# A change to a kernel

A Trainium2 kernel in raw Bass. Each change is traced through the code before it is run; then its result is given, and at the end why.

## The inputs

From the reference program:

~~~python
D_MODEL = 1024
BATCH = 1
SEQ = 256
DEPTH = 2
N_MIXERS = 2
N_RET = (DEPTH + 1) // 2
N_LRU = DEPTH // 2
RET_HEADS = D_MODEL // 256
RET_DK = 256
RET_DV = 2 * RET_DK
RET_QK_W = RET_HEADS * RET_DK
RET_V_W = RET_HEADS * RET_DV
RET_CHUNK = 128
ROPE_BASE = 10000.0
LRU_WIDTH = 1536
LRU_BLOCK = 256
LRU_BLOCKS = LRU_WIDTH // LRU_BLOCK
LRU_CONV = 4
LRU_C = 8.0
D_FF = ((8 * D_MODEL // 3 + 255) // 256) * 256
NORM_EPS = 1e-6
DEPTH_2 = 1
GRID_W = 64
CTX_LEN = 256
D_SSD = D_MODEL
SSD_HEADDIM = 64
SSD_HEADS = D_SSD // SSD_HEADDIM
SSD_GROUPS = 4
SSD_HEADS_PER_GROUP = SSD_HEADS // SSD_GROUPS
SSD_STATE = 128
CONV_W = 5
CHUNK = 128
CONV_DIM = D_SSD + 2 * SSD_GROUPS * SSD_STATE
D_FOURIER = D_MODEL // 2
FOURIER_GROUPS = 4
FOURIER_CH = D_FOURIER // FOURIER_GROUPS
D_MIX = D_SSD + D_FOURIER
D_PROJ = D_SSD + CONV_DIM + 2 * SSD_HEADS + D_FOURIER
N_EXPERT_GROUPS = 4
EXPERTS_PER_GROUP = 8
N_EXPERTS = N_EXPERT_GROUPS * EXPERTS_PER_GROUP
TOP_K_INNER = 2
def setup_inputs(seed=0):
    out = dict(first_inputs(seed))
    for name, value in second_inputs(seed + 1).items():
        if name != "x":
            out[name + "_2"] = value
    return out
def setup_inputs(seed=0):
    import zlib
    import numpy as np
    out = dict(_drawn_inputs(seed))
    spreads = {}
    factors = {'lru_gate_b': 14.461,
     'ctx_2': 4.232,
     'norm1_2': 2.885,
     'conv_b_2': 8.0,
     'd_skip_2': 200.0,
     'ssd_norm_2': 3.546,
     'b_rg_2': 21.957,
     'b_re_2': 18.345,
     'norm2_2': 3.251}
    for name, (base, spread) in spreads.items():
        noise = np.random.default_rng([zlib.crc32(name.encode()), seed]).standard_normal(out[name].shape)
        drawn = base * np.exp(spread * noise) if base else spread * noise
        out[name] = jnp.asarray(drawn.astype(out[name].dtype))
    for name, factor in factors.items():
        out[name] = (out[name] * factor).astype(out[name].dtype)
    return out
~~~

## The kernel

This version passes the check below. Parts that the changes do not touch are left out, as marked.

~~~python
from contextlib import ExitStack
import numpy as np
import concourse.bass as bass
from concourse import mybir
F32 = mybir.dt.float32
F32R = mybir.dt.float32r
I32 = mybir.dt.int32
ALU = mybir.AluOpType
ACT = mybir.ActivationFunctionType
AX_X = mybir.AxisListType.X
P = 128
T = 256
D = 1024
KD = D // P
EPS = 1e-6
HEADS, DK, DV = 4, 256, 512
KV = HEADS * DV // P
LW = 1536
KL = LW // P
LCONV = 4
LPAD = LCONV - 1
FF = 2816
KF = FF // P
SH, SP_, SG_, SN = 16, 64, 4, 128
KX, KB = D // P, SG_ * SN // P
CONV = 5
CPAD = CONV // 2
ND = 2 * SH
FG = 4
NG, NJ, FE = 4, 8, 512
NE = NG * NJ
KE = FE // P
CAP = 64
UNIT = 4096
BPU = UNIT // P
BPC = 8
CHUNK = BPC * P
SPLIT = 3
RING = 6
ROT = 6
STAT, MODB = 6, 7
STRIP = 32
# ... lines 43 to 51 left out
NVEC = _n
# ... lines 53 to 62 left out
DENSE = _n
DENSE_SLOTS = 5
SLOT = [u % DENSE_SLOTS for u in range(DENSE)]
# ... lines 66 to 76 stand in the diff
OUTER = ("ret_g", "ffn_in0", "lru_u", "ffn_in1")
CHUNK_UNIT = [(UNIT_AT[_name, _i * BPC // BPU], _i * BPC % BPU * P) for _name, (_f, _c) in CHUNK_AT.items()
# ... lines 79 to 81 left out
TILE, _seq = {}, []
def _tiles(name, n):
    _seq.extend((name, i) for i in range(n))
# ... lines 85 to 96 left out
_tiles("ret_out", 4)
# ... lines 98 to 102 left out
_tiles("lru_y", KL // 2)
# ... lines 104 to 107 left out
_tiles("ffn_in1", 2 * KF // 2)
_tiles("ffn_out1", 4)
# ... lines 110 to 115 left out
_tiles("ssd_dt", 1)
for _m in range(KB):
    _seq.append(("ssd_in", KX + KB + _m))
    if _m < TURN_LAG:
# ... lines 120 to 126 stand in the diff
    yield "cb", 0
# ... lines 128 to 135 left out
        yield "y", pair
# ... lines 137 to 144 stand in the diff
    ctx = ExitStack()
    with ctx:
# ... lines 147 to 150 left out
        def over(of, off, name, *dims):
            return nc.alloc_sbuf_tensor_at(name, [P, *dims], F32R, offset=base[of] + 4 * off)
        def sem(name):
            return ctx.enter_context(nc.semaphore(name))
        ps = ctx.enter_context(nc.psum_tensor("ps", [P, 8, 512], F32))
        base = {}
        ring = [sb(f"ring{s}", [P, UNIT]) for s in range(RING)]
        X = sb("X", [P, KD, T])
        ones = sb("ones", [P, P])
        ident = sb("ident", [P, P])
        upper = sb("upper", [P, P])
        iota = sb("iota", [P, CAP])
        vec = sb("vec", [P, NVEC])
        cst = sb("cst", [P, 2560])
        lnb = sb("lnb", [P, T])
        rstd = sb("rstd", [P, T])
        mod = sb("mod", [P, 6 * KD, 2])
        coef = sb("coef", [P, 3, KD])
        csil = sb("csil", [P, KD, STRIP])
        act2 = sb("act2", [P, 2, 512])
        small = sb("small", [P, 640])
        rounds = sb("rounds", [P, 1], I32)
        a_lat = sb("a_lat", [ND, T])
        wdt = sb("wdt", [P, KD, ND])
        HM = sb("HM", [P, 2 * KD, T])
        SQ = sb("SQ", [P, KD, T])
        work = sb("work", [P, 13888])
        H, M = HM[:, 0:KD, :], HM[:, KD:2 * KD, :]
# ... lines 179 to 181 left out
        def cut(v, *dims):
            if len(dims) == 1:
                return v
            if len(dims) == 2:
                return v.rearrange("p (a b) -> p a b", b=dims[1])
            return v.rearrange("p (a b c) -> p a b c", b=dims[1], c=dims[2])
        def at(off, *dims, of=None):
            return cut((work if of is None else of)[:, off:off + int(np.prod(dims))], *dims)
        def col(name, i=0, n=1, rows=P):
            return vec[0:rows, VOFF[name][0] + i:VOFF[name][0] + i + n]
# ... lines 192 to 203 left out
        w_at = [("ring5", 0), ("ring5", 2 * CHUNK), ("HM", 0)]
# ... lines 205 to 214 stand in the diff
        lr_tail = at(12324, KL - KD, T)
# ... lines 216 to 224 left out
        xs_lat, b_lat, c_lat = at(1560, KX, T), at(3608, KB, T), at(4632, KB, T)
        xs_tok, b_tok = at(5656, 4, D), at(9752, 2, KB * P)
        mix = at(10776, KX + FG, T)
# ... lines 228 to 240 left out
        ccs = cst[:, 0:256]
# ... lines 242 to 250 stand in the diff
        rt = at(704, 24, 64)
        S2, SGb, SGt = over("work", 2240, "S2", 2, 2, T), at(3264, 2, 2, T), over("work", 4288, "SGt", 2, T)
        xg = at(7504, 2, KD, T)
        gs, hs, hT = at(4800, FE), at(5312, FE), at(6848, KE, P)
        yp_hi, yp_lo = over("work", 5824, "yp_hi", D), over("HM", 0, "yp_lo", D)
# ... lines 256 to 259 left out
        slot_used = [sem(f"slot_used{i}") for i in range(RING)]
# ... lines 261 to 267 stand in the diff
            "th_ready", "lsq_arg", "lsq_ready", "go_ready", "mod_full", "mod_ready", "conv_ready", "wt_ready",
# ... lines 269 to 272 left out
        def bank(t):
            return ps[:, t % ROT, :]
        def await_room(pe, t):
            if t >= ROT:
                pe.wait_ge(bank_read[t % ROT], t // ROT)
        def await_full(eng, t):
            eng.wait_ge(bank_full[t % ROT], t // ROT + 1)
        def await_read(eng, t):
            eng.wait_ge(bank_read[t % ROT], t // ROT + 1)
        def chunks_by(name, j):
            first, count = CHUNK_AT[name]
# ... lines 284 to 290 stand in the diff
            return min(upto, first + count) if name == "lru_y" else upto
# ... lines 292 to 296 left out
                    eng.wait_ge(first_in[j], 16)
# ... lines 298 to 304 stand in the diff
                await_read(eng, TILE[f"ffn_in{i}", KF - 1])
            elif kind == "ret":
                eng.wait_ge(s["rope_done"], 2 * HEADS)
            elif kind == "lru":
                eng.wait_ge(s["pool_ready"], KL)
# ... lines 310 to 313 left out
        def _(sp):
# ... lines 315 to 327 left out
            def load_expert(n, unit):
                i = EXPERT_SLOT[n]
                sp.dma_start(ring[i][:, :], a["experts"][bass.ds(unit, 1)].rearrange("u p n -> (u p) n")).then_inc(
                    slot_full[i], 16)
            def expert_rest(done):
                with sp.Fori(0, EXPERT_UNITS // RING - 1) as b:
                    for n in range(RING):
# ... lines 335 to 343 stand in the diff
            sp.wait_ge(s["route_ready"], 1)
            n_rounds = sp.value_load(rounds[0:1, 0:1], min_val=1, max_val=T // CAP)
            with sp.If(n_rounds > 1):
                with sp.Fori(1, n_rounds) as r:
                    for n in range(RING):
                        early = 1 if n >= RING - 2 else 0
# ... lines 350 to 356 stand in the diff
        def _(pool):
            for j in range(4):
                pool.wait_ge(first_in[j], 16)
            pool.dma_start(cst[:, :], a["ret_cst"]).then_inc(s["ld_ret"], 16)
# ... lines 361 to 365 left out
            def settle(x):
                x.then_inc(s["pool_step"], 1)
                steps[0] += 1
                pool.wait_ge(s["pool_step"], steps[0])
# ... lines 370 to 386 left out
            await_read(pool, TILE["ffn_out1", 3])
# ... lines 388 to 394 stand in the diff
                if h >= 4:
                    await_full(pool, TILE["y", h // 2 - 2])
# ... lines 397 to 404 stand in the diff
            def weights(name, i):
                u = UNIT_AT[name, i]
                await_unit(pe, u)
                if u:
                    left.append(slot_used[SLOT[u - 1]])
                return ring[SLOT[u]]
            def mm(o, l, r, start, stop, inc=None):
                i = pe.matmul(o, l, r, start=start, stop=stop)
                if left:
                    assert inc is None
                    i.then_inc(left.pop(), 1)
                elif inc is not None:
                    i.then_inc(inc, 1)
# ... lines 418 to 434 left out
            def chunk_begin(n):
                pe.wait_ge(s["w_lo_ready"], n + 1)
                chunk_end()
                behind[0] = True
            def chunk_end():
                if behind[0]:
                    left.append(s["chunk_used"])
                behind[0] = False
# ... lines 443 to 497 left out
            def norm_sums(squares):
                for j in range(4):
                    squares(j)
                    for c in (2 * j, 2 * j + 1):
                        mm(ps[:, STAT, 0:T], ones[:, :], SQ[:, c, :], c == 0, c == KD - 1,
                           s["stats_full"] if c == KD - 1 else None)
            def squares_of_input(i):
                return lambda j: pe.wait_ge(s["sq_ready"], 4 * i + j + 1)
# ... lines 506 to 521 left out
            def turned(t, srcs, last=True):
                for n, src in enumerate(srcs):
                    i = pe.transpose(bank(t)[:, n * P:(n + 1) * P], src, ident[:, :])
                i.then_inc(bank_full[t % ROT], 1)
# ... lines 526 to 678 left out
                gemm("ssd_z", "ssd_z", 2, KD, lambda c: hcat[:, c, T:2 * T], first_block=2 * j * KD, first_tile=j)
# ... lines 680 to 692 left out
            i.then_inc(bank_full[t % ROT], 1)
            dft_tokens(0)
            dft_tokens(1)
# ... lines 696 to 701 stand in the diff
# ... lines 702 to 723 left out
            for kind, i in head_order():
# ... lines 725 to 737 left out
                else:
# ... lines 739 to 746 left out
                    for part in range(6):
                        for h in (2 * i, 2 * i + 1):
# ... lines 749 to 758 left out
                            mm(bank(t)[rows, cols], x, y, part == 0, part == 5,
# ... lines 760 to 797 stand in the diff
            mm(bank(t)[:, 0:NE], upper[:, :], msk[:, 0, :], True, True)
            mm(bank(t)[:, NE:2 * NE], ones[:, :], msk[:, 0, :], True, False)
# ... lines 800 to 808 stand in the diff
# ... lines 809 to 814 left out
            def gather(tp, half, first):
                for c in range(4 * half, 4 * half + 4):
                    o = ps[:, first + c % 4 // 2, c % 2 * T:(c % 2 + 1) * T]
                    for tau in range(2):
                        for n, x in enumerate((t_hi, t_lo)):
                            i = pe.matmul(o, x[:, tau, c * P:(c + 1) * P], S2[:, tp, tau, :], start=tau + n == 0,
# ... lines 821 to 830 stand in the diff
                    for n in range(4):
                        pair, tp, par = turns * 4 + n, n // 2, n % 2
# ... lines 833 to 837 left out
                        for up in range(2):
                            if up:
                                pe.wait_ge(s["yp_ready"], pair + 1)
                                pe.wait_ge(s["ylo_ready"], pair + 1)
# ... lines 842 to 849 stand in the diff
                                       w[e][:, c * FE:(c + 1) * FE], c == 0, c == KD - 1,
                                       s["gu_full"] if e == 1 and c == KD - 1 else None)
                        pe.wait_ge(s["sc_free"], turns * 20 + (5 * n + 5))
# ... lines 853 to 856 left out
                        pe.wait_ge(s["sel_ready"], turns * 2 + (tp + 2))
                        gather(1 - tp, par, 2)
                        pe.wait_ge(s["hs_ready"], pair + 1)
                        for c in range(KE):
# ... lines 861 to 868 stand in the diff
                                for e in range(2):
                                    lo = c * D + half * 512
# ... lines 871 to 878 left out
        def _(act):
            steps = [0]
            def fn(o, i, f, inc=None, **kw):
                x = act.activation(o, i, f, **kw)
                if inc is not None:
                    x.then_inc(inc, 1)
                return x
            def settle(x):
                x.then_inc(s["act_step"], 1)
                steps[0] += 1
                act.wait_ge(s["act_step"], steps[0])
            def read(t, o, f=ACT.Copy, cols=512, **kw):
                await_full(act, t)
                fn(o, bank(t)[:, 0:cols], f, bank_read[t % ROT], **kw)
            def pairs(v, j):
                return v[:, 2 * j:2 * j + 2, :].rearrange("p a b -> p (a b)")
            def squares(src, ready):
                for j in range(4):
                    ready(j)
                    fn(pairs(SQ, j), pairs(src, j), ACT.Square, s["sq_ready"])
            def inv_rms(n):
                act.wait_ge(s["stats_full"], n + 1)
                if n and n != 9:
                    await_norm(act, n - 1)
                settle(fn(lnb[:, :], ps[:, STAT, 0:T], ACT.Ln, scale=1.0 / D, bias=col("eps")))
                fn(rstd_of(n), lnb[:, :], ACT.Exp, s["rstd_ready"], scale=-0.5)
            def modulated(k, dst, gain, shift):
                for c in range(KD):
                    act.wait_ge(s["scaled_ready"], KD * k + c + 1)
                    fn(dst(c), dst(c), ACT.Identity, s["h_ready"], scale=gain(c), bias=shift(c))
# ... lines 909 to 943 left out
            def weights_hi(upto):
                for n in range(chunk[0], upto):
# ... lines 946 to 948 left out
# ... lines 949 to 955 stand in the diff
                for c in range(KD):
                    act.wait_ge(s["h_ready"], KD * i + c + 1)
# ... lines 958 to 1108 left out
            def y_square(j):
                act.wait_ge(s["y_ready"], 2 * j + 2)
                fn(ysq[j], pairs(xs_lat, j), ACT.Square, s["sq_ready"])
            def dft_in(g):
                read(TILE["dft", 3 * g], zz[:, g % 2, :])
# ... lines 1114 to 1120 stand in the diff
            dft_in(1)
# ... lines 1122 to 1131 left out
            dft_tokens(3)
# ... lines 1133 to 1138 stand in the diff
            for h in range(SH):
                t = TILE["row", h]
                await_full(act, t)
# ... lines 1142 to 1157 left out
                fn(dm, dm, ACT.Exp, s["dec_ready"], scale=-1.0 if h % 2 == 0 else 1.0)
# ... lines 1159 to 1186 stand in the diff
                    for n in range(4):
                        pair, tp, par = turns * 4 + n, n // 2, n % 2
# ... lines 1189 to 1193 left out
                        act.wait_ge(s["y_full"], pair + 1)
# ... lines 1195 to 1201 stand in the diff
            def settle(x):
                x.then_inc(s["dve_step"], 1)
                steps[0] += 1
                dve.wait_ge(s["dve_step"], steps[0])
            def tt(o, x, y, op, inc=None):
                i = dve.tensor_tensor(out=o, in0=x, in1=y, op=op)
                if inc is not None:
                    i.then_inc(inc, 1)
                return i
            def ts(o, x, s1, op0, s2=None, op1=None, inc=None):
                i = dve.tensor_scalar(o, x, s1, s2, op0, op1) if op1 is not None else dve.tensor_scalar(o, x, s1, None, op0)
                if inc is not None:
                    i.then_inc(inc, 1)
                return i
            def stt(o, x, sc, y, op0, op1, inc=None):
                i = dve.scalar_tensor_tensor(out=o, in0=x, scalar=sc, in1=y, op0=op0, op1=op1)
                if inc is not None:
                    i.then_inc(inc, 1)
                return i
# ... lines 1221 to 1406 left out
            dve.wait_ge(s["rstd_ready"], 8)
            for j in range(4):
                scaled_output(j)
                residual(3, j)
# ... lines 1411 to 1418 stand in the diff
            normed(9, lambda c: X[:, c, :], lambda c: hcat[:, c, T:2 * T])
# ... lines 1420 to 1465 left out
            t = TILE["dt_tok", 0]
# ... lines 1467 to 1472 stand in the diff
# ... lines 1473 to 1501 left out
            def clamped(h):
                t = TILE["row", h]
                await_full(dve, t)
                if h >= 4:
                    await_full(dve, TILE["y", h // 2 - 2])
                dm = decm[:, h % 4, :]
                for j in range(2):
                    mid = T - j * P
# ... lines 1510 to 1515 stand in the diff
# ... lines 1516 to 1525 left out
                if h % 2 == 0 and h >= 4:
# ... lines 1527 to 1555 stand in the diff
            def reduce(o, x, op):
                return dve.tensor_reduce(o, x, AX_X, op)
# ... lines 1558 to 1603 left out
            await_full(dve, t)
            dve.wait_ge(s["msk_ready"], 1)
            settle(stt(pos1[:, :, :], cut(bank(t)[:, 0:2 * NE], 2, NE), 1.0, msk[:, :, :], ADD, MUL))
# ... lines 1607 to 1640 stand in the diff
# ... lines 1641 to 1658 left out
                dve.wait_ge(s["moe_init"], r + 2)
            scatter_add(n_rounds * (5 * NE // 2), 0)
            dve.wait_ge(s["sc_free"], n_rounds * (5 * NE // 2) + 6)
# ... lines 1662 to 1668 stand in the diff
        x = np.concatenate([x, np.zeros((P, n * UNIT - x.shape[1]), x.dtype)], 1)
    return x.reshape(P, n, UNIT).transpose(1, 0, 2)
# ... lines 1671 to 1676 left out
def _outer_blocks(w, tiles=None):
# ... lines 1678 to 1681 left out
    first = x[:, :BPC].transpose(0, 2, 1, 3)
    return _units(np.concatenate([first.reshape(P, -1), x[:, BPC:].reshape(P, -1)], 1))
def _mix_blocks(w):
    kt, mt = w.shape[0] // P, w.shape[1] // P
    x = w.reshape(kt, P, mt, P).transpose(1, 0, 2, 3)
    return _units(np.concatenate([x[:, KX:].reshape(P, -1), x[:, :KX].transpose(0, 2, 1, 3).reshape(P, -1)], 1))
def _rows(w):
    return w.reshape(-1, P, w.shape[1]).transpose(1, 0, 2)
def _cols(x):
# ... lines 1691 to 1709 left out
    for tau in range(2):
# ... lines 1711 to 1722 left out
    wr = one["ret_w_in"][0]
    lo = 2 * HEADS * DK
# ... lines 1725 to 1755 left out
    vec = np.zeros((P, NVEC), np.float32)
# ... lines 1757 to 1782 left out
    wroute = np.concatenate([one["w_rg_2"][0], one["w_re_2"][0].transpose(1, 0, 2).reshape(D, NE)], 1)
# ... lines 1784 to 1798 left out
~~~

## The check

Each version is built for the chip and then run in the instruction-level simulator with its race detector on. The run must end, and the outputs must be finite and agree with the reference within bounds. A version can fail by a data race, a semaphore race, a deadlock, NaN or inf, wrong values, a read of memory that it has not written, or a refusal by the build. The simulator fills memory that was never written with NaN and refuses most reads of bytes that still belong to an earlier tile.

## Change 1, to the kernel above

~~~diff
--- before.py
+++ after.py
@@ -66,11 +66,12 @@
 TURN = [SLOT[:u].count(SLOT[u]) for u in range(DENSE)]
 DENSE_USES = [SLOT.count(i) for i in range(RING)]
 PART_SLOT = 5
-EXPERT_SLOT = [PART_SLOT] + [(DENSE + i) % DENSE_SLOTS for i in range(DENSE_SLOTS)]
+FOUR_SLOT = DENSE % DENSE_SLOTS
+EXPERT_SLOT = [(DENSE + i) % DENSE_SLOTS for i in (1, 0, 2, 3, 4)] + [PART_SLOT]
 CHUNK_AT, _n = {}, 0
 for _name, _blocks_of in (("ret_g", KV * KD), ("ret_v", KV * KD), ("ret_q", KD * KD), ("ret_k", KD * KD),
                           ("ret_out", KV * KD), ("ffn_in0", 2 * KF * KD), ("ffn_out0", KF * KD), ("lru_u", KL * KD),
-                          ("lru_y", KL * KD), ("ffn_in1", 2 * KF * KD), ("ffn_out1", KF * KD)):
+                          ("lru_y", KL * KD), ("ffn_in1", 2 * KF * KD), ("ffn_out1", KF * KD), ("mix_out", KD * (KX + FG))):
     CHUNK_AT[_name] = _n, _blocks_of // BPC
     _n += _blocks_of // BPC
 CHUNKS = _n
@@ -120,7 +121,7 @@
         _seq.append(("turn", KX + KB - TURN_LAG + _m))
 _tiles("ssd_f", 2)
 for _item in (("ssd_z", 0), ("dft", 0), ("dft", 3), ("ssd_z", 1), ("dt_tok", 0), ("dft", 1), ("dft", 4), ("dft", 6), ("dft", 9),
-              ("ssd_z", 2), ("dft", 2), ("dft", 5), ("dft", 7), ("dft", 10), ("ssd_z", 3), ("dft", 8), ("dft", 11)):
+              ("ssd_z", 2), ("shift", 0), ("dft", 2), ("dft", 5), ("dft", 7), ("dft", 10), ("ssd_z", 3), ("dft", 8), ("dft", 11)):
     _seq.append(_item)
 _tiles("state", SG_)
 def head_order():
@@ -137,8 +138,9 @@
 for _kind, _i in head_order():
     _seq.append((_kind, _i))
 _tiles("mix_out", 4)
+_tiles("route", 1)
 _tiles("t_tok", 4)
-_tiles("route", 2)
+_seq.append(("route", 1))
 for _n, _item in enumerate(_seq):
     TILE[_item] = _n
 def two_blocks(nc, a, out):
@@ -205,10 +207,15 @@
         w_hi = [over(of, off, f"w_hi{n}", CHUNK) for n, (of, off) in enumerate(w_at)]
         w_lo = [over(of, off + CHUNK, f"w_lo{n}", CHUNK) for n, (of, off) in enumerate(w_at)]
         sg_hi, sg_lo = over("work", 0, "sg_hi", KV, T), over("work", 8192, "sg_lo", KV, T)
+        MIX0 = CHUNK_AT["mix_out"][0]
+        def set_of(n):
+            return (n - MIX0) % SPLIT if n >= MIX0 else n % SPLIT
         def part_hi(n):
-            return w_hi[n % SPLIT]
+            return w_hi[set_of(n)]
         def part_lo(n):
-            return w_lo[n % SPLIT]
+            return w_lo[set_of(n)]
+        def set_free(n):
+            return MIX0 if MIX0 <= n < MIX0 + SPLIT else n - SPLIT + 1
         sq2, scaled_up = at(6180, KD, T), at(13312, 2, T)
         upad, uc, gy, li = at(0, KL, LPAD + T), at(3108, KL, T), at(6180, KL, T), at(9252, KL, T)
         la = at(0, KL, T)
@@ -242,9 +249,17 @@
         clx, slx = at(256, 2, T, of=flat_cst), at(768, 2, T, of=flat_cst)
         smask = at(1280, 2, 384, of=flat_cst)
         zz = at(0, 2, 512)
+        four = f"ring{FOUR_SLOT}"
+        four_hi, four_lo = over(four, 0, "four_hi", FG, T), over(four, FG * T, "four_lo", FG, T)
+        y_hi, y_lo = over("work", 5656, "y_hi", KX, T), over("work", 7704, "y_lo", KX, T)
+        t_raw = at(7504, 4, 512)
+        rstd_tok, dev_tok = small[:, 452:454], small[:, 454:456]
+        shift_bias = small[:, 456:456 + NG + NE]
+        csil_flat = csil[:, :, :].rearrange("p a b -> p (a b)")
+        wdt_flat = wdt[:, :, :].rearrange("p a b -> p (a b)")
+        wr = [cut(x[:, 0:4 * (NG + NE)], 4, NG + NE) for x in (csil_flat, wdt_flat)]
         t_hi, t_lo = over("HM", KD * T, "t_hi", 2, D), over("work", 11600, "t_lo", 2, D)
         macc = SQ
-        wroute = at(0, KD, NG + NE)
         logits = at(288, 2, NG + NE)
         posP, gateP = at(7360, NE // 4 + 1, 8), at(7432, NE // 4 + 1, 8)
         msk, gw, pos1 = at(512, 2, NE), at(576, 2, NE), at(640, 2, NE)
@@ -261,7 +276,8 @@
         bank_full = [sem(f"bank_full{i}") for i in range(ROT)]
         bank_read = [sem(f"bank_read{i}") for i in range(ROT)]
         s = {n: sem(n) for n in (
-            "ld_vec", "rtok_full", "rtok_ready", "g_ready", "gate_hi", "gate_lo",  "ld_glob", "ld_ret", "ld_ssd", "ld_ctx", "ld_wdt", "ld_wfour", "ld_route",
+            "ld_vec", "rtok_full", "rtok_ready", "g_ready", "gate_hi", "gate_lo",  "ld_glob", "ld_ret", "ld_ssd", "ld_ctx", "ld_wdt", "ld_wfour", "ld_route", "four_hi_ready", "y_hi_ready", "y_lo_ready", "dev_ready", "rtk_ready", "t_ready",
+            "bias_ready", "zero_ready",
             "ones_set", "csil_zero", "csil_ready", "w_hi_ready", "w_lo_ready", "chunk_used", "in_hi_ready", "in_lo_ready",
             "sq_ready", "osq_ready", "sum_ready", "silu_ready", "hid_ready", "gy_ready", "pool_ready", "pool_step", "stats_full", "rstd_ready", "scaled_ready", "h_ready", "x_ready", "rope_done",
             "on_ready", "omv_ready", "osd_ready", "pads_zero", "uc_ready", "lsp_dve", "lsp_act", "a_ready",
@@ -284,7 +300,7 @@
             if name == "ret_v":
                 return first + 4 * (j + 1) + 2
             if name == "ret_out" or name.startswith("ffn_out"):
-                return min(first + -(-2 * (j + 1) * (KV if name == "ret_out" else KF) // BPC) + 2, CHUNKS)
+                return min(first + -(-2 * (j + 1) * (KV if name == "ret_out" else KF) // BPC) + 2, CHUNK_AT["mix_out"][0])
             if name in OUTER and j < 4:
                 return first + 10 + j // 2
             upto = first + 2 * (j + 1) + 2
@@ -298,7 +314,7 @@
         def rstd_of(n):
             return act2[:, 0, 0:T] if n == 9 else rstd[:, :]
         NORMS = [("ret", 0), ("x", 0), ("ffn", 0), ("x", 1), ("lru", 0), ("x", 2), ("ffn", 1), ("x", 3), ("h", 0), ("h", 1),
-                 ("h", 2), ("h", 3), ("h", 4)]
+                 ("h", 2), ("h", 3)]
         def await_norm(eng, n):
             kind, i = NORMS[n]
             if kind == "ffn":
@@ -335,9 +351,12 @@
                         early = 2 if n >= RING - 2 else 1
                         sp.wait_ge(slot_used[EXPERT_SLOT[n]], b + done + (DENSE_USES[EXPERT_SLOT[n]] + early))
                         load_expert(n, b * RING + n + RING)
-            sp.wait_ge(s["chunk_used"], CHUNKS)
             for n in range(RING):
-                if EXPERT_SLOT[n] != PART_SLOT:
+                if EXPERT_SLOT[n] == PART_SLOT:
+                    sp.wait_ge(s["chunk_used"], CHUNKS)
+                else:
+                    if EXPERT_SLOT[n] == FOUR_SLOT:
+                        sp.wait_ge(s["chunk_used"], MIX0 + FG)
                     sp.wait_ge(slot_used[EXPERT_SLOT[n]], DENSE_USES[EXPERT_SLOT[n]])
                 load_expert(n, n)
             expert_rest(0)
@@ -350,7 +369,7 @@
                         sp.wait_ge(slot_used[EXPERT_SLOT[n]], r * (EXPERT_UNITS // RING) + (DENSE_USES[EXPERT_SLOT[n]] + early))
                         load_expert(n, n)
                     expert_rest(r * (EXPERT_UNITS // RING))
-            sp.wait_ge(s["h_ready"], KD * 5)
+            sp.wait_ge(s["h_ready"], KD * 4)
             sp.dma_start(out, H).then_inc(s["out_done"], 16)
             sp.wait_ge(s["out_done"], 16)
         @block.gpsimd
@@ -388,7 +407,10 @@
             pool.dma_start(cst[:, 0:2048], a["ssd_cst"]).then_inc(s["ld_ssd"], 16)
             pool.dma_start(ctxT, a["ctx"]).then_inc(s["ld_ctx"], 16)
             pool.wait_ge(s["mod_full"], 12)
+            pool.dma_start(wr[0], a["wroute"][:, 0:4, :]).then_inc(s["ld_route"], 16)
             pool.dma_start(wfour, a["wfour"].rearrange("p (a b) n -> p a (b n)", a=2)).then_inc(s["ld_wfour"], 16)
+            await_full(pool, TILE["ssd_dt", 0])
+            pool.dma_start(wr[1], a["wroute"][:, 4:8, :]).then_inc(s["ld_route"], 16)
             await_full(pool, TILE["state", SG_ - 1])
             for h in range(SH):
                 await_read(pool, TILE["row", h])
@@ -397,8 +419,15 @@
                 cg = c_lat[:, h // 4:h // 4 + 1, :].to_broadcast([P, 2, T])
                 pool.tensor_tensor(out=cut(ce_at[h % 4], 2, T), in0=cut(act2[:, h % 2, :], 2, T), in1=cg, op=ALU.mult).then_inc(
                     s["ce_ready"], 1)
-            pool.wait_ge(s["y_ready"], KX)
-            pool.dma_start(wroute, a["wroute"]).then_inc(s["ld_route"], 16)
+            for j in (1, 2):
+                pool.wait_ge(s["sq_ready"], 4 * 7 + j + 1)
+                settle(pool.tensor_tensor(out=SQ[:, 0:2, :], in0=SQ[:, 0:2, :], in1=SQ[:, 2 * j:2 * j + 2, :], op=ALU.add))
+            pool.tensor_tensor(out=SQ[:, 0, :], in0=SQ[:, 0, :], in1=SQ[:, 1, :], op=ALU.add).then_inc(s["sum_ready"], 1)
+            for j in range(4):
+                pool.wait_ge(s["t_ready"], j + 1)
+                tau, part = j // 2, slice(j % 2 * 512, (j % 2 + 1) * 512)
+                pool.tensor_tensor(out=t_lo[:, tau, part], in0=t_raw[:, j, :], in1=t_hi[:, tau, part].bitcast(F32),
+                                   op=ALU.subtract).then_inc(s["tlo_ready"], 1)
         @block.tensor
         def _(pe):
             left = []
@@ -696,6 +725,12 @@
             dft_in(2)
             dft_in(3)
             gate_tile(2)
+            pe.wait_ge(s["ld_route"], 32)
+            t = TILE["shift", 0]
+            await_room(pe, t)
+            for c in range(KD):
+                mm(bank(t)[:, 0:NG + NE], mod[:, 3 * KD + c, 0:1].to_broadcast([P, P]), wr[c // 4][:, c % 4, :], c == 0,
+                   c == KD - 1, bank_full[t % ROT] if c == KD - 1 else None)
             pe.wait_ge(s["ld_wfour"], 16)
             dft_out(0)
             dft_out(1)
@@ -760,38 +795,56 @@
                                bank_full[t % ROT] if part == 5 and h % 2 else None)
                     if i % 2 and i > 1:
                         y_sums(i // 2 - 1)
+            def logits(j):
+                t = TILE["route", 0]
+                await_read(pe, TILE["mix_out", j])
+                for tau in range(2):
+                    for c in (2 * j, 2 * j + 1):
+                        last = tau == 1 and c == KD - 1
+                        mm(bank(t)[:, tau * 64:tau * 64 + NG + NE], X[:, c, tau * P:(tau + 1) * P], wr[c // 4][:, c % 4, :],
+                           tau == 0 and c == 0, last, bank_full[t % ROT] if last else None)
             for j in range(4):
                 await_room(pe, TILE["mix_out", j])
+            await_room(pe, TILE["route", 0])
+            n_outer = KD * (FG + 2)
             for b in range(KD * (KX + FG)):
-                c, m = (KX + b // KD, b % KD) if b < KD * FG else ((b - KD * FG) % KX, (b - KD * FG) // KX)
+                c, m = ((KX + b // KD) % (KX + FG), b % KD) if b < n_outer else (2 + (b - n_outer) % 6, (b - n_outer) // 6)
                 t = TILE["mix_out", m // 2]
                 if b % BPU == 0:
-                    w = weights("mix_out", b // BPU)
-                if b == KD * FG:
+                    weights("mix_out", b // BPU)
+                if b == KD:
                     y_sums(3)
-                if m == 0:
-                    if c < KX:
-                        pe.wait_ge(s["h_ready"], KD * 2 + c + 1)
-                    else:
-                        await_read(pe, TILE["dft", 3 * (c - KX) + 2])
+                n = MIX0 + b // BPC
+                if b % BPC == 0:
+                    chunk_begin(n)
+                wh, wl = (w[:, b % BPC * P:(b % BPC + 1) * P] for w in (part_hi(n), part_lo(n)))
+                if c >= KX:
+                    xh, xl = four_hi[:, c - KX, :], four_lo[:, c - KX, :]
+                    await_read(pe, TILE["dft", 3 * (c - KX) + 2])
+                else:
+                    xh, xl = y_hi[:, c, :], y_lo[:, c, :]
+                    pe.wait_ge(s["y_lo_ready"], c + 1)
                 last = c == KX - 1 and m % 2 == 1
-                mm(bank(t)[:, m % 2 * T:(m % 2 + 1) * T], w[:, b % BPU * P:(b % BPU + 1) * P], mix[:, c, :],
-                   c == KX and m % 2 == 0, last, bank_full[t % ROT] if last else None)
+                o = bank(t)[:, m % 2 * T:(m % 2 + 1) * T]
+                mm(o, wh, xh, c == KX and m % 2 == 0, False)
+                mm(o, wh, xl, False, False)
+                mm(o, wl, xh, False, last, bank_full[t % ROT] if last else None)
+                if last and m > 1:
+                    logits(m // 2 - 1)
+            chunk_end()
             left.append(slot_used[SLOT[DENSE - 1]])
-            norm_sums(squares_of_input(7))
-            pe.wait_ge(s["ld_route"], 16)
-            pe.wait_ge(s["h_ready"], KD * 4)
-            t = TILE["route", 0]
+            logits(3)
+            pe.wait_ge(s["sum_ready"], 5)
+            pe.wait_ge(s["sq_ready"], 4 * 8)
+            for tau in range(2):
+                for n, c in enumerate((0, KD - 2, KD - 1)):
+                    mm(ps[:, STAT, T + tau:T + tau + 1], SQ[:, c, tau * P:(tau + 1) * P], ones[:, 0:1], n == 0, n == 2,
+                       s["rtok_full"] if tau == 1 and n == 2 else None)
             for tau in range(2):
                 for half in range(2):
                     tt = TILE["t_tok", 2 * tau + half]
                     await_room(pe, tt)
-                    turned(tt, [H[:, 4 * half + c, tau * P:(tau + 1) * P] for c in range(4)])
-            await_room(pe, t)
-            for tau in range(2):
-                for c in range(KD):
-                    mm(bank(t)[:, tau * 64:tau * 64 + NG + NE], H[:, c, tau * P:(tau + 1) * P], wroute[:, c, :],
-                       c == 0, c == KD - 1, bank_full[t % ROT] if tau == 1 and c == KD - 1 else None)
+                    turned(tt, [X[:, 4 * half + c, tau * P:(tau + 1) * P] for c in range(4)])
             t = TILE["route", 1]
             await_room(pe, t)
             pe.wait_ge(s["msk_ready"], 1)
@@ -800,9 +853,6 @@
             mm(bank(t)[:, NE:2 * NE], upper[:, :], msk[:, 1, :], False, True)
             mm(bank(t)[:, 2 * NE:3 * NE], ones[:, :], msk[:, 0, :], True, False)
             mm(bank(t)[:, 2 * NE:3 * NE], ones[:, :], msk[:, 1, :], False, True, bank_full[t % ROT])
-            pe.wait_ge(s["route_ready"], 1)
-            pe.wait_ge(s["moe_init"], 1)
-            n_rounds = pe.value_load(rounds[0:1, 0:1], min_val=1, max_val=T // CAP)
             def scatter(use0, n0, par):
                 for part in range(4):
                     pe.wait_ge(s["sc_free"], use0 + (n0 + max(part, 1) + 1))
@@ -821,10 +871,17 @@
                                           stop=tau + n == 2)
                     if c % 2:
                         i.then_inc(s["gath_full"], 1)
+            for j in range(4):
+                await_read(pe, TILE["t_tok", j])
+            await_read(pe, TILE["route", 0])
+            await_read(pe, TILE["route", 1])
             pe.wait_ge(s["tlo_ready"], 4)
-            pe.wait_ge(s["sel_ready"], 1)
+            pe.wait_ge(s["eq_ready"], 1)
             gather(0, 0, 2)
             gather(0, 1, 4)
+            pe.wait_ge(s["route_ready"], 1)
+            pe.wait_ge(s["moe_init"], 1)
+            n_rounds = pe.value_load(rounds[0:1, 0:1], min_val=1, max_val=T // CAP)
             with pe.Fori(0, n_rounds) as r:
                 with pe.Fori(0, EXPERT_UNITS // BODY) as b:
                     turns = r * (EXPERT_UNITS // BODY) + b
@@ -842,8 +899,8 @@
                                 scatter(turns * 20, 5 * n, 1 - par)
                             w = expert_weights(2 * up), expert_weights(2 * up + 1)
                             for c in range(KD):
-                                if par == 0 and up == 0 and c % 2 == 0:
-                                    pe.wait_ge(s["xg_ready"], turns * 8 + (4 * tp + c // 2 + 1))
+                                if par == 0 and up == 0:
+                                    pe.wait_ge(s["xg_ready"], turns * 16 + (8 * tp + c + 1))
                                 for e in range(2):
                                     lo = par * P + e * CAP
                                     mm(ps[e * CAP:(e + 1) * CAP, up, :], xg[:, tp, c, lo:lo + CAP],
@@ -861,8 +918,6 @@
                             i = pe.transpose(ps[:, 0, c * P:(c + 1) * P], hs[:, c * P:(c + 1) * P], ident[:, :])
                         i.then_inc(s["ht_full"], 1)
                         pe.wait_ge(s["ht_ready"], pair + 1)
-                        if n == 0:
-                            pe.wait_ge(s["xg_ready"], turns * 8 + 4)
                         w = expert_weights(4), expert_weights(5)
                         for c in range(KE):
                             for half in range(2):
@@ -949,7 +1004,11 @@
                     else:
                         act.wait_ge(first_in[n], 16)
                     if n >= SPLIT:
-                        act.wait_ge(s["chunk_used"], n - SPLIT + 1)
+                        act.wait_ge(s["chunk_used"], set_free(n))
+                    if n == MIX0:
+                        await_full(act, TILE["ssd_z", 3])
+                    if n == MIX0 + 2:
+                        await_full(act, TILE["y", KX - 1])
                     fn(part_hi(n)[:, :], ring[SLOT[u]][:, lo:lo + CHUNK], ACT.Copy, s["w_hi_ready"])
                 chunk[0] = max(chunk[0], upto)
             def input_hi(i):
@@ -1114,7 +1173,11 @@
             def dft_tokens(g):
                 read(TILE["dft", 3 * g + 1], spec[:, g % 2, :], cols=T)
             def dft_out(g):
-                read(TILE["dft", 3 * g + 2], mix[:, KX + g, :], cols=T)
+                t = TILE["dft", 3 * g + 2]
+                await_full(act, t)
+                if g == 0:
+                    await_full(act, TILE["ssd_z", 1])
+                fn(four_hi[:, g, :], bank(t)[:, 0:T], ACT.Copy, s["four_hi_ready"])
             act.wait_ge(s["conv_ready"], KX + 2 * KB)
             gate_tile(0)
             dft_in(0)
@@ -1133,6 +1196,7 @@
             gate_tile(3)
             dft_out(2)
             dft_out(3)
+            weights_hi(MIX0 + 2)
             for g in range(SG_):
                 read(TILE["state", g], h0[:, g, :])
             await_read(act, TILE["dt_tok", 0])
@@ -1159,28 +1223,48 @@
                 if h >= 7 and h % 4 == 3:
                     y_square(h // 4 - 1)
             y_square(3)
+            weights_hi(MIX0 + 3)
             inv_rms(10)
-            squares(X, lambda j: await_read(act, TILE["mix_out", j]))
-            inv_rms(11)
-            modulated(2, lambda c: H[:, c, :], lambda c: coef[:, 2, c:c + 1], lambda c: mod[:, 3 * KD + c, 0:1])
-            for tau in range(2):
-                for half in range(2):
-                    t = TILE["t_tok", 2 * tau + half]
-                    await_full(act, t)
-                    fn(t_hi[:, tau, half * 512:(half + 1) * 512], bank(t), ACT.Copy, s["thi_ready"])
+            fn(dev_tok, vec[:, 0:2], ACT.Sqrt)
+            weights_hi(MIX0 + 4)
+            for c in range(KX):
+                act.wait_ge(s["h_ready"], KD * 2 + c + 1)
+                fn(y_hi[:, c, :], xs_lat[:, c, :], ACT.Copy, s["y_hi_ready"])
+                if c in (1, 3):
+                    weights_hi(MIX0 + 5 + c // 2)
+            for j in range(4):
+                weights_hi(min(CHUNKS, MIX0 + 10 + j))
+                await_read(act, TILE["mix_out", j])
+                fn(pairs(SQ, j), pairs(X, j), ACT.Square, s["sq_ready"])
+            act.wait_ge(s["rtok_full"], 2)
+            fn(dev_tok, ps[:, STAT, T:T + 2], ACT.Sqrt, s["dev_ready"], scale=1.0 / D, bias=col("eps"))
+            def token_rows(j):
+                t = TILE["t_tok", j]
+                await_full(act, t)
+                if j == 0:
+                    act.wait_ge(s["rtk_ready"], 1)
+                tau, part = j // 2, slice(j % 2 * 512, (j % 2 + 1) * 512)
+                fn(t_raw[:, j, :], bank(t), ACT.Copy, scale=rstd_tok[:, tau:tau + 1])
+                fn(t_hi[:, tau, part], bank(t), ACT.Copy, bank_read[t % ROT], scale=rstd_tok[:, tau:tau + 1])
+            token_rows(0)
             act.wait_ge(s["exp_arg"], 1)
             fn(rt[:, 1, 0:8], rt[:, 0, 0:8], ACT.Exp, s["exp_ready"])
+            token_rows(1)
             act.wait_ge(s["exp_arg"], 2)
             fn(rt[:, 14, 0:2], rt[:, 13, 0:2], ACT.Exp, s["exp_ready"])
-            act.wait_ge(s["route_ready"], 1)
-            n_rounds = act.value_load(rounds[0:1, 0:1], min_val=1, max_val=T // CAP)
+            token_rows(2)
+            token_rows(3)
             def gathered(tp, half, first, count):
                 for n in range(2):
                     act.wait_ge(s["gath_full"], count + (n + 1))
-                    c = 4 * half + 2 * n
-                    fn(xg[:, tp, c:c + 2, :].rearrange("p a b -> p (a b)"), ps[:, first + n, :], ACT.Copy, s["xg_ready"])
+                    for m in range(2):
+                        c = 4 * half + 2 * n + m
+                        fn(xg[:, tp, c, :], ps[:, first + n, m * T:(m + 1) * T], ACT.Identity, s["xg_ready"],
+                           scale=coef[:, 2, c:c + 1], bias=mod[:, 3 * KD + c, 0:1])
             gathered(0, 0, 2, 0)
             gathered(0, 1, 4, 2)
+            act.wait_ge(s["route_ready"], 1)
+            n_rounds = act.value_load(rounds[0:1, 0:1], min_val=1, max_val=T // CAP)
             with act.Fori(0, n_rounds) as r:
                 with act.Fori(0, EXPERT_UNITS // BODY) as b:
                     turns = r * (EXPERT_UNITS // BODY) + b
@@ -1195,7 +1279,7 @@
                         act.wait_ge(s["gcol_ready"], pair + 1)
                         fn(yp_hi[:, :], ps[:, 4:6, :].rearrange("p a b -> p (a b)"), ACT.Copy, s["yp_ready"], scale=gcol[:, par, :])
             squares(X, x_after(4))
-            inv_rms(12)
+            inv_rms(11)
         @block.vector
         def _(dve):
             steps = [0]
@@ -1411,8 +1495,8 @@
             dve.wait_ge(s["mod_full"], 12)
             bm = col("b_mod", 0, 6 * KD).unsqueeze(2).to_broadcast([P, 6 * KD, 2])
             settle(tt(mod[:, :, :], ps[:, MODB, 0:12 * KD].rearrange("p (a b) -> p a b", b=2), bm, ADD))
-            for n, (chunk, which, gain) in enumerate(((1, 1, "norm1"), (1, 0, "norm1"), (4, 0, "norm2"))):
-                i = stt(coef[:, n, :], mod[:, chunk * KD:(chunk + 1) * KD, which], 1.0, col(gain, 0, KD), ADD, MUL)
+            for n, (part, which, gain) in enumerate(((1, 1, "norm1"), (1, 0, "norm1"), (4, 0, "norm2"))):
+                i = stt(coef[:, n, :], mod[:, part * KD:(part + 1) * KD, which], 1.0, col(gain, 0, KD), ADD, MUL)
             settle(i)
             dve.wait_ge(s["ld_ctx"], 16)
             normed(8, lambda c: ctxT[:, c, :], lambda c: hcat[:, c, 0:T])
@@ -1467,6 +1551,17 @@
             await_full(dve, t)
             dve.tensor_copy(tok6[:, :, :].rearrange("p a b -> p (a b)"), bank(t)[:, 0:6 * ND]).then_inc(bank_read[t % ROT], 1)
             await_read(dve, t)
+            t = TILE["shift", 0]
+            await_full(dve, t)
+            tt(shift_bias, bank(t)[:, 0:NG + NE], col("b_route", 0, NG + NE), ADD, bank_read[t % ROT])
+            for half in range(2):
+                gain = coef[:, 2, 4 * half:4 * half + 4].unsqueeze(2).to_broadcast([P, 4, NG + NE])
+                tt(wr[half], wr[half], gain, MUL, s["bias_ready"])
+            for g in range(FG):
+                t = TILE["dft", 3 * g + 2]
+                dve.wait_ge(s["four_hi_ready"], g + 1)
+                tt(four_lo[:, g, :], bank(t)[:, 0:T], four_hi[:, g, :].bitcast(F32), SUB, bank_read[t % ROT])
+                await_read(dve, t)
             for m in range(KX):
                 await_read(dve, TILE["turn", m])
             await_full(dve, TILE["ssd_z", 3])
@@ -1510,6 +1605,7 @@
                     ts(dm[:, j * 384:j * 384 + mid], bank(t)[:, j * P:T], tok6[:, j, h:h + 1], SUB, 0.0, ALU.min)
                     ts(dm[:, j * 384 + mid:(j + 1) * 384], bank(t)[:, T:T + (j + 1) * P], tok6[:, j, SH + h:SH + h + 1], SUB,
                        0.0, ALU.min, inc=s["cl_ready"] if j else None)
+            weights_lo(MIX0 + 2)
             await_full(dve, TILE["state", SG_ - 1])
             masked(0)
             for h in range(SH):
@@ -1527,29 +1623,34 @@
                     y_out(h // 2 - 2)
             y_out(KX - 2)
             y_out(KX - 1)
-            normed(10, lambda c: xs_lat[:, c, :], lambda c: mix[:, c, :], lambda c: col("ssd_norm", c))
+            weights_lo(MIX0 + 4)
+            def y_rest(c):
+                dve.wait_ge(s["y_hi_ready"], c + 1)
+                tt(y_lo[:, c, :], xs_lat[:, c, :], y_hi[:, c, :].bitcast(F32), SUB, s["y_lo_ready"])
+            dve.wait_ge(s["rstd_ready"], 11)
+            for c in range(KX):
+                stt(xs_lat[:, c, :], xs_lat[:, c, :], col("ssd_norm", c), rstd[:, :], MUL, MUL, s["h_ready"])
+                if c:
+                    y_rest(c - 1)
+                if c in (2, 4):
+                    weights_lo(MIX0 + 4 + c // 2)
+            y_rest(KX - 1)
             for j in range(4):
                 t = TILE["mix_out", j]
+                weights_lo(min(CHUNKS, MIX0 + 10 + j))
                 await_full(dve, t)
                 for m in range(2):
                     c = 2 * j + m
                     stt(X[:, c, :], bank(t)[:, m * T:(m + 1) * T], mod[:, 2 * KD + c, 0:1], X[:, c, :], MUL, ADD,
                         bank_read[t % ROT] if m == 1 else None)
-            normed(11, lambda c: X[:, c, :], lambda c: H[:, c, :])
-            dve.memset(macc[:, :, :], 0.0)
-            dve.memset(yp_hi[:, :].bitcast(F32), 0.0).then_inc(s["yp_ready"], 1)
-            dve.memset(SGt[:, 0, :].bitcast(F32), 0.0).then_inc(s["sc_free"], 1)
-            dve.memset(SGt[:, 1, :].bitcast(F32), 0.0).then_inc(s["sc_free"], 1)
-            for tau in range(2):
-                for half in range(2):
-                    t = TILE["t_tok", 2 * tau + half]
-                    part = slice(half * 512, (half + 1) * 512)
-                    dve.wait_ge(s["thi_ready"], 2 * tau + half + 1)
-                    tt(t_lo[:, tau, part], bank(t), t_hi[:, tau, part].bitcast(F32), SUB, s["tlo_ready"])
             t = TILE["route", 0]
             await_full(dve, t)
-            bias = col("b_route", 0, NG + NE).unsqueeze(1).to_broadcast([P, 2, NG + NE])
-            tt(logits[:, :, :], cut(bank(t)[:, 0:128], 2, 64)[:, :, 0:NG + NE], bias, ADD, bank_read[t % ROT])
+            dve.wait_ge(s["dev_ready"], 1)
+            dve.reciprocal(rstd_tok, dev_tok).then_inc(s["rtk_ready"], 1)
+            dve.wait_ge(s["rtk_ready"], 1)
+            for tau in range(2):
+                stt(logits[:, tau, :], bank(t)[:, tau * 64:tau * 64 + NG + NE], rstd_tok[:, tau:tau + 1], shift_bias, MUL, ADD,
+                    bank_read[t % ROT] if tau == 1 else None)
             await_read(dve, t)
             def wide(x, n):
                 return x.unsqueeze(2).to_broadcast([P, 2, n])
@@ -1607,34 +1708,45 @@
             pP = posP[:, 0:NE // 4, :].rearrange("p a (t e) -> p t a e", t=2)
             gP = gateP[:, 0:NE // 4, :].rearrange("p a (t e) -> p t a e", t=2)
             for tau in range(2):
-                ts(pP[:, tau], cut(pos1[:, tau, :], NE // 4, 4), 1.0, SUB)
+                i = ts(pP[:, tau], cut(pos1[:, tau, :], NE // 4, 4), 1.0, SUB)
+            settle(i)
+            reduce(rt[:, 22, 0:1], bank(t)[:, 2 * NE:3 * NE], MAX).then_inc(bank_read[t % ROT], 1)
+            iota8 = iota[:, :].unsqueeze(1).to_broadcast([P, 8, CAP])
+            def scatter_add(use0, n0):
+                for part in range(4):
+                    dve.wait_ge(s["sc_full"], use0 + (n0 + part + 1))
+                    m2 = macc[:, 2 * part:2 * part + 2, :]
+                    tt(m2, m2, cut(ps[:, 6 + (n0 + part) % 2, :], 2, T), ADD, s["sc_free"])
+            def whole(x, lo):
+                return x.rearrange("p a b -> p (a b)")[:, bass.ds(lo, 8)].unsqueeze(2).to_broadcast([P, 8, CAP])
+            def select(lo, tp, count):
+                pc, gc = whole(posP, lo), whole(gateP, lo)
+                sel = cut(S2[:, tp, :, :].rearrange("p a b -> p (a b)"), 8, CAP)
+                tt(sel, iota8, pc, EQ, s["eq_ready"])
+                dve.wait_ge(s["eq_ready"], count)
+                tt(cut(SGb[:, tp, :, :].rearrange("p a b -> p (a b)"), 8, CAP), sel.bitcast(F32), gc, MUL, s["sel_ready"])
+            tt(cut(S2[:, 0, :, :].rearrange("p a b -> p (a b)"), 8, CAP), iota8, whole(posP, 0), EQ, s["eq_ready"])
+            for tau in range(2):
                 i = ts(gP[:, tau], cut(gw[:, tau, :], NE // 4, 4), 1.0, MUL)
             settle(i)
             ts(posP[:, NE // 4, :], posP[:, 0, :], float(CAP), SUB)
             settle(dve.tensor_copy(gateP[:, NE // 4, :], gateP[:, 0, :]))
-            settle(reduce(rt[:, 22, 0:1], bank(t)[:, 2 * NE:3 * NE], MAX))
+            await_read(dve, t)
             settle(ts(rt[:, 22, 1:2], rt[:, 22, 0:1], float(CAP), ALU.is_gt, 1.0, ADD))
             for n in range(2, T // CAP):
                 settle(stt(rt[:, 22, 1:2], rt[:, 22, 0:1], float(CAP * n), rt[:, 22, 1:2], ALU.is_gt, ADD))
             dve.tensor_copy(rounds[:, 0:1], rt[:, 22, 1:2]).then_inc(s["route_ready"], 1)
             dve.wait_ge(s["route_ready"], 1)
             ts(rt[:, 23, 0:1], rt[:, 22, 0:1], 1.0, MUL, inc=s["moe_init"])
+            dve.wait_ge(s["eq_ready"], 1)
+            tt(cut(SGb[:, 0, :, :].rearrange("p a b -> p (a b)"), 8, CAP),
+               cut(S2[:, 0, :, :].rearrange("p a b -> p (a b)"), 8, CAP).bitcast(F32), whole(gateP, 0), MUL, s["sel_ready"])
+            dve.memset(yp_hi[:, :].bitcast(F32), 0.0).then_inc(s["yp_ready"], 1)
+            dve.memset(yp_lo[:, :].bitcast(F32), 0.0).then_inc(s["ylo_ready"], 1)
+            dve.memset(SGt[:, 0, :].bitcast(F32), 0.0).then_inc(s["sc_free"], 1)
+            dve.memset(SGt[:, 1, :].bitcast(F32), 0.0).then_inc(s["sc_free"], 1)
+            dve.memset(macc[:, :, :], 0.0)
             n_rounds = dve.value_load(rounds[0:1, 0:1], min_val=1, max_val=T // CAP)
-            iota8 = iota[:, :].unsqueeze(1).to_broadcast([P, 8, CAP])
-            def scatter_add(use0, n0):
-                for part in range(4):
-                    dve.wait_ge(s["sc_full"], use0 + (n0 + part + 1))
-                    m2 = macc[:, 2 * part:2 * part + 2, :]
-                    tt(m2, m2, cut(ps[:, 6 + (n0 + part) % 2, :], 2, T), ADD, s["sc_free"])
-            def select(lo, tp, count):
-                pc = posP.rearrange("p a b -> p (a b)")[:, bass.ds(lo, 8)].unsqueeze(2).to_broadcast([P, 8, CAP])
-                gc = gateP.rearrange("p a b -> p (a b)")[:, bass.ds(lo, 8)].unsqueeze(2).to_broadcast([P, 8, CAP])
-                sel = cut(S2[:, tp, :, :].rearrange("p a b -> p (a b)"), 8, CAP)
-                tt(sel, iota8, pc, EQ, s["eq_ready"])
-                dve.wait_ge(s["eq_ready"], count)
-                tt(cut(SGb[:, tp, :, :].rearrange("p a b -> p (a b)"), 8, CAP), sel.bitcast(F32), gc, MUL, s["sel_ready"])
-            select(0, 0, 1)
-            dve.memset(yp_lo[:, :].bitcast(F32), 0.0).then_inc(s["ylo_ready"], 1)
             with dve.Fori(0, n_rounds) as r:
                 with dve.Fori(0, EXPERT_UNITS // BODY) as b:
                     turns = r * (EXPERT_UNITS // BODY) + b
@@ -1662,7 +1774,7 @@
             for c in range(KD):
                 stt(X[:, c, :], macc[:, c, :], mod[:, 5 * KD + c, 0:1], X[:, c, :], MUL, ADD,
                     s["x_ready"])
-            normed(12, lambda c: X[:, c, :], lambda c: H[:, c, :], lambda c: col("final", c))
+            normed(11, lambda c: X[:, c, :], lambda c: H[:, c, :], lambda c: col("final", c))
 def _units(x):
     n = -(-x.shape[1] // UNIT)
     if n * UNIT != x.shape[1]:
~~~

### Trace

1. Hunks in diff order.
 - Constants: `FOUR_SLOT`, new `EXPERT_SLOT` order, `mix_out` joins `CHUNK_AT`.
 - Tiles: `("shift", 0)` added; `route 0` now precedes the `t_tok` tiles.
 - Sets: `MIX0`, `set_of`, `set_free`.
 - Views: `four_hi/lo` in a ring slot, `y_hi/lo`, `t_raw` in `work`, small columns 452 to 491, `wr` over `csil` and `wdt`.
 - Semaphores: ten new names, `t_ready` among them; `NORMS` loses one entry.
 - SP: expert loads gated on `chunk_used`; final `h_ready` target 32.
 - Pool: two route DMAs, sums over `SQ`, `t_lo` subtraction.
 - PE: shift product, split mix product, logits from X, token statistics, early gather.
 - ACT: `four_hi`, weight chunks, `y_hi`, `token_rows`, `gathered` with gain and shift.
 - DVE: shift bias, scaled `wr`, `four_lo`, `y_lo`, new logits, moved memsets.
 - `normed(12)` becomes `normed(11)`.

2. Does `four_hi` land on live weights? `mix_out` has 96 blocks of 128 columns, 12288 columns, three units of 4096. If the preceding units are the two of `ssd_z`, as the tile order suggests, `FOUR_SLOT` last holds unit DENSE-5, read by `ssd_z` tiles 0 and 1. ACT waits `await_full(act, TILE["ssd_z", 1])` before g=0. The two views take 2048 of 4096 columns. The unit list is left out, so this closes only as far as that list agrees.

3. May an expert load overwrite `four`? PE block b uses c = (8 + b//8) % 12: b=0 gives 8, b=31 gives 11, b=32 gives 0. All `four` reads are in chunks MIX0 to MIX0+3. `chunk_used` reaches MIX0+4 on a matmul of the next chunk, and the Trainium skill's TensorE page says that matmuls complete in program order. `sp.wait_ge(s["chunk_used"], MIX0 + FG)` closes it. Slot 5 waits for `CHUNKS`.

4. Do the mix indices cover everything? n_outer is 48. At b=40, c=1. At b=48, c=2, m=0; at b=53, c=7, m=0; at b=95, c=7, m=7. Each m gets all 12 values of c. The start is at c=8 with m even, and the odd half finds clear bits and overwrites, as the PSUM page describes. The last matmul is c=7, m odd.

5. Can `assert inc is None` fire? `left` gains at most two entries at b%8==0 (b=0, 32, 64 have both), and the block's first two matmuls pop them. The third may carry the increment. After the loop `left` holds `chunk_used` and the last `slot_used`; `logits(3)` issues four matmuls, the first two pop and only the fourth has an increment. `y_sums(3)` at b=8 comes before `chunk_begin`, with `left` already empty. No assertion.

6. Are chunk sets released? `set_free` gives MIX0 for the first three mix chunks and MIX0+1 for MIX0+3. The chunk MIX0+3 reuses set 0, freed when chunk MIX0 is finished. ACT makes MIX0 and MIX0+1 before the states, and DVE makes their low halves before the heads. MIX0+2, in HM, waits for the last y tile. PE in turn does not wait for a mix chunk before those y tiles. No cycle here.

7. Is `wr` written and scaled before use? The pool overwrites `csil` after `mod_full` 12 and `wdt` after the `ssd_dt` tile is full; 4*36=144 columns fit in 256. PE waits `ld_route` 32, both DMAs in full. DVE scales in place after the shift tile is full. PE's logits wait on a later DVE `bank_read` of `mix_out`, and DVE awaits its own later `bank_read` events in between. Ordered.

8. Do the norm counts agree? One `norm_sums` and one rms are removed. `inv_rms(11)` needs `stats_full` 12; `NORMS[10]` is ("h", 2), `h_ready` 24, met by the eight `stt` increments. The final norm raises it to 32, the SP target. The squares of X raise `sq_ready` from 28 to 32, and PE waits `4 * 8`. These agree.

9. Are the `SQ` sums sound? The pool adds pairs 1 and 2 into pair 0 with `settle` between, then channel 1 into 0: six channels. PE adds channels 6 and 7. Columns T and T+1 of bank 6 each restart the bits, but the first column is then complete. DVE clears `macc` only after `dev_ready`, which follows `rtok_full` 2. The earlier `rtok_full` and `sum_ready` increments are left out; the targets 2 and 5 cannot be confirmed.

10. Can the token rows complete? PE transposes X into four `t_tok` banks. ACT does, for each j:
`fn(t_raw[:, j, :], bank(t), ACT.Copy, scale=rstd_tok[:, tau:tau + 1])`, with no `inc`;
`fn(t_hi[:, tau, part], bank(t), ACT.Copy, bank_read[t % ROT], scale=...)`, raising `bank_read`.
`fn` increments only when its fourth argument is given, and only that semaphore. The gate `rtk_ready` is raised by DVE's reciprocal, so ACT gets through all four rows once DVE has supplied `exp_arg`.

11. Who raises what the pool awaits? The pool's added loop begins with `pool.wait_ge(s["t_ready"], j + 1)`, that is 1, 2, 3, 4, before each subtraction. Is there an increment of `t_ready`? The old rows raised `thi_ready` and the removed DVE lines waited for it. The new rows raise neither. Among the added lines `t_ready` occurs only in the list of names and in this wait. Could an omitted line raise it? Those lines belong to the earlier version too, and the printed consumers there used `thi_ready`; `t_ready` enters the semaphore dictionary only with this diff. A lookup of it in the passing kernel would have had no entry. So the value stays 0 and the wait for 1 is never met.

12. What follows? At j=0 the pool stops. `tlo_ready` is raised only by its subtraction and stays 0. PE passes the `t_tok` and `route` reads and stops at `pe.wait_ge(s["tlo_ready"], 4)`. No gather is issued, so ACT stops at `gath_full` 1. DVE can finish routing, enters its loop and waits for `eq_ready`-related or scatter results that depend on PE. SP waits for expert slots to be used and never reaches the output.

13. Could another failure be met earlier? `t_raw` (7504 to 9552) covers parts of `y_hi` and `y_lo`, but ACT writes it after `rtok_full` 2, behind every mix matmul. `xg` on the same bytes is written after `gath_full`, behind the pool's reads. Gather banks 2 to 5 are guarded by the reads of all four `t_tok` tiles and both route tiles. `fn(dev_tok, vec[:, 0:2], ACT.Sqrt)` takes a root of two vector columns whose contents are left out; a negative value there would give NaN before being overwritten. Columns 452 to 491 of `small` could meet another hidden use. Neither shows a fault in the printed lines.

14. Weighing: the missing producer of `t_ready` is certain on every schedule, since no order of the engines supplies an increment. The hidden `vec` contents and `small` columns are only possibilities. The forecast is a hang with the pool at `t_ready` and PE at `tlo_ready`.

Verdict before the run: it deadlocks (chance of passing: 3 in 100).

### Result

The version deadlocked.

~~~text
DeadlockException: Deadlock detected!
simulate(): machine quiescent with 18 timeline(s) still parked — deadlock:
  core 0 I-11893: parked on SemWait { wait: SyncWait { sync_type: semaphore, id: 211, ant_name: Some("sc_full"), wait_mode: sem_ge_reg, wait_value: None, wait_reg: Some("DVE_tmp_11890") }, receive_overhead_ns: 7 }
  core 0 I-12109: parked on SemWait { wait: SyncWait { sync_type: semaphore, id: 118, ant_name: Some("slot_used4"), wait_mode: sem_ge_reg, wait_value: None, wait_reg: Some("SP_tmp_261") }, receive_overhead_ns: 0 }
  core 0 I-571: parked on SemWait { wait: SyncWait { sync_type: semaphore, id: 150, ant_name: Some("t_ready"), wait_mode: sem_ge_imm, wait_value: Some(1), wait_reg: None }, receive_overhead_ns: 35 }
  core 0 I-7751: parked on SemWait { wait: SyncWait { sync_type: semaphore, id: 222, ant_name: Some("tlo_ready"), wait_mode: sem_ge_imm, wait_value: Some(4), wait_reg: None }, receive_overhead_ns: 12 }
  core 0 I-9913: parked on SemWait { wait: SyncWait { sync_type: semaphore, id: 209, ant_name: Some("gath_full"), wait_mode: sem_ge_imm, wait_value: Some(1), wait_reg: None }, receive_overhead_ns: 8 }
[cut]
~~~

## Trying a fix

Step 11 found it. I-571 is the pool parked on `t_ready` for 1; I-7751, on `tlo_ready` for 4, and I-9913, on `gath_full` for 1, follow. The existing `bank_read` increment comes after both row copies, so the pool can wait for that instead.

~~~diff
--- before.py
+++ after.py
@@ -425,5 +425,5 @@
             pool.tensor_tensor(out=SQ[:, 0, :], in0=SQ[:, 0, :], in1=SQ[:, 1, :], op=ALU.add).then_inc(s["sum_ready"], 1)
             for j in range(4):
-                pool.wait_ge(s["t_ready"], j + 1)
+                await_read(pool, TILE["t_tok", j])
                 tau, part = j // 2, slice(j % 2 * 512, (j % 2 + 1) * 512)
                 pool.tensor_tensor(out=t_lo[:, tau, part], in0=t_raw[:, j, :], in1=t_hi[:, tau, part].bitcast(F32),
~~~

Each `t_tok` tile has its own bank, and ACT raises its `bank_read` on the `t_hi` copy, queued after `t_raw`. The pool then raises `tlo_ready` to 4 and the gathers start. No later tile uses those banks, so the count is stable. The risks are the detector wanting a separate increment for `t_raw`, and a fault in the expert loop, whose waits are partly left out and which this run never got through. Chance of passing: 79 in 100.

The patched version gave wrong values.

~~~text
output 0 (1, 256, 1024): relative error 1.124e+00 (under 2e-2 is asked for); farthest at (0, 165, 610): 5.9476752281188965 for -6.454625606536865
~~~

### A second try, on top of the first

The first fault is gone: the run ends, and a fault hidden behind it shows, output 0 with relative error 1.124. `_mix_blocks` packs 32 blocks for c=8 to 11, then all of c=0 to 7 under each m. The change set `n_outer = KD * (FG + 2)`, so PE reads c=0 and 1 with m innermost up to b=47, then c=2 to 7 under each m. At b=33 the packed block is c=1, m=0, but PE uses it as c=0, m=1; at b=48 it is c=0, m=2, used as c=2, m=0. Thus wrong weights meet wrong activations. The packing was left unchanged. A repair must lay blocks in PE's order; doing so in the packing keeps the new loop order, which starts y products before all eight channels are ready.

~~~diff
--- before.py
+++ after.py
@@ -1797,5 +1797,6 @@
     kt, mt = w.shape[0] // P, w.shape[1] // P
     x = w.reshape(kt, P, mt, P).transpose(1, 0, 2, 3)
-    return _units(np.concatenate([x[:, KX:].reshape(P, -1), x[:, :KX].transpose(0, 2, 1, 3).reshape(P, -1)], 1))
+    return _units(np.concatenate([x[:, KX:].reshape(P, -1), x[:, :2].reshape(P, -1),
+                                  x[:, 2:KX].transpose(0, 2, 1, 3).reshape(P, -1)], 1))
 def _rows(w):
     return w.reshape(-1, P, w.shape[1]).transpose(1, 0, 2)
~~~

The packing now gives 32 blocks, then 16 for c=0 and 1, then 48 for c=2 to 7 under each m: still 96 blocks in three units, in the order PE reads. No wait or address changes, so the completed schedule should stand. What remains is a possible further value fault in the routing from X or the expert path, which wrong mix results would have masked. Chance of passing: 88 in 100.

The patched version passed the check.

The passing run confirms both repairs together, with simulated numbers inside the bounds; it was not run on a chip. The run of the first patch showed that the new wait ends the deadlock, while no run tested the packing line alone. Each patch cures its fault, adds no order beyond what the handoff needs, and gives up no part of the change. The names `t_ready` and `zero_ready` stay in the dictionary unused and could be removed.

## Why change 1 failed

A wait needs an instruction that raises its semaphore; that rule comes from the code and the message. Before the change DVE made `t_lo` itself, behind `thi_ready`, which the old copies raised. The count that the pool now waits for has a real producer: the `t_hi` copy raises it, behind the `t_raw` copy on ScalarE's strict FIFO queue. A chip would hang as well: the Trainium skill's debugging page lists unsatisfiable semaphore waits as a cause of hangs.

The wrong values come from a second rule. The block that PE reads at a position must be the one that the host packed there; PE takes position `b` in turn here, so the packing has to follow its loop order. The earlier loop took c=0 to 7 under each m, just as `_mix_blocks` packed them, so the two agreed. No semaphore guards that agreement, and only the comparison with the reference can show its loss.

The trace in hindsight. Step 11 decided it by finding no producer; it rested partly on left-out lines, and the parked wait settles that doubt.

Step 1 is false in "ten new names": the diff adds eight, from `four_hi_ready` to `zero_ready`. Step 5 is false in giving b=0 both entries: the kernel before it passed with SP waiting for all its `CHUNKS`, so the last earlier chunk is already closed and `chunk_begin` at b=0 adds no `chunk_used`; its conclusion stands. Step 12's "eq_ready-related" is false as a possible stop, since DVE raises `eq_ready` itself; the message shows DVE at `sc_full`.

Step 4 recounts PE's indices correctly but never compares them with `_mix_blocks`, so the weight order fault was missed. Step 2 rested on the left-out unit list, and step 9 on unseen increments; PE reaching `tlo_ready` settles the targets 2 and 5 as reachable. The patched version leaves every line behind these doubts as it was and passes, so neither they nor step 13's doubts about `vec` and `small` hid a fault that this check can see.

To carry over. When a handoff gets a new semaphore, find the instruction that raises it as well as the wait. When a matmul loop changes its block order, compare it with the host function that packs the weights.
